# A change to a kernel

A Trainium2 kernel in Tile for eight cores. Each change is traced through the code before it is run; then its result is given, and at the end why.

## The inputs

From the reference program:

~~~python
D_MODEL = 1024
BATCH = 1
SEQ = 256
DEPTH = 1
PLE_DIM = 256
MOBA_HEADS = 8
MOBA_HEAD_DIM = 64
MOBA_BLOCK = 256
MOBA_TOPK = 3
MOBA_Q_CHUNK = 32
ROPE_THETA = 500000.0
PARTIAL_ROT = MOBA_HEAD_DIM // 4
MOBA_W = MOBA_HEADS * MOBA_HEAD_DIM
MLA_HEADS = 8
MLA_Q_LORA = 512
MLA_KV_LORA = 256
MLA_NOPE = 64
MLA_ROPE = 32
MLA_V = 64
MLA_QK = MLA_NOPE + MLA_ROPE
MLA_ROPE_THETA = 10000.0
ATTN_Q_BLOCK = 128
PEER_HEADS = 8
PEER_N_KEYS = 128
PEER_N_EXPERTS = PEER_N_KEYS * PEER_N_KEYS
PEER_KEY_DIM = 256
PEER_TOPK = 16
PEER_TOKEN_CHUNK = 128
N_BRANCH = 2
IN_SPLITS = [MOBA_W, 2 * MOBA_W, 3 * MOBA_W, 3 * MOBA_W + MLA_Q_LORA,
             3 * MOBA_W + MLA_Q_LORA + MLA_KV_LORA,
             3 * MOBA_W + MLA_Q_LORA + MLA_KV_LORA + MLA_ROPE,
             3 * MOBA_W + MLA_Q_LORA + MLA_KV_LORA + MLA_ROPE + D_MODEL]
IN_COLS = 3 * MOBA_W + MLA_Q_LORA + MLA_KV_LORA + MLA_ROPE + N_BRANCH * D_MODEL
DEEPNORM_ALPHA = (2.0 * DEPTH) ** 0.25
NEG_INF = -1e30
def setup_float32(seed: int = 0) -> dict:
    key = jax.random.key(0)
    ks = jax.random.split(key, 24)
    f32 = jnp.float32
    L, D = DEPTH, D_MODEL
    def nrm(k, shape, scale):
        return jax.random.normal(k, shape, f32) * scale
    return {
        "x": nrm(ks[0], (BATCH, SEQ, D), 1.0),
        "p": nrm(ks[1], (DEPTH, BATCH, SEQ, PLE_DIM), 1.0),
        "w_in": nrm(ks[2], (L, D, IN_COLS), D ** -0.5),
        "b_gates": nrm(ks[3], (L, N_BRANCH, D), 0.02),
        "mla_q_norm": 1.0 + nrm(ks[4], (L, MLA_Q_LORA), 0.02),
        "w_q_up": nrm(ks[5], (L, MLA_Q_LORA, MLA_HEADS * MLA_QK), MLA_Q_LORA ** -0.5),
        "mla_kv_norm": 1.0 + nrm(ks[6], (L, MLA_KV_LORA), 0.02),
        "w_kv_up": nrm(ks[7], (L, MLA_KV_LORA, MLA_HEADS * (MLA_NOPE + MLA_V)), MLA_KV_LORA ** -0.5),
        "w_branch_moba": nrm(ks[8], (L, MOBA_W, D), MOBA_W ** -0.5),
        "w_branch_mla": nrm(ks[9], (L, MLA_HEADS * MLA_V, D), (MLA_HEADS * MLA_V) ** -0.5),
        "w_out": nrm(ks[10], (L, D, D), D ** -0.5 * DEEPNORM_BETA),
        "ln1_g": 1.0 + nrm(ks[11], (L, D), 0.02),
        "ln1_b": nrm(ks[12], (L, D), 0.02),
        "peer_w_q": nrm(ks[13], (L, D, PEER_HEADS * PEER_KEY_DIM), D ** -0.5),
        "peer_sub_keys": nrm(ks[14], (L, PEER_HEADS, 2, PEER_N_KEYS, PEER_KEY_DIM // 2), (PEER_KEY_DIM // 2) ** -0.5),
        "peer_u": nrm(ks[15], (L, PEER_N_EXPERTS, D), D ** -0.5),
        "peer_v": nrm(ks[16], (L, PEER_N_EXPERTS, D), DEEPNORM_BETA),
        "w_ple_proj": nrm(ks[17], (L, PLE_DIM, D), PLE_DIM ** -0.5 * DEEPNORM_BETA),
        "w_ple_gate": nrm(ks[18], (L, D, D), D ** -0.5),
        "b_ple_gate": nrm(ks[19], (L, D), 0.02),
        "ln2_g": 1.0 + nrm(ks[20], (L, D), 0.02),
        "ln2_b": nrm(ks[21], (L, D), 0.02),
    }
def setup_float32(seed=0):
    import zlib
    import numpy as np
    out = dict(_drawn_inputs(seed))
    spreads = {}
    factors = {'b_gates': 8.0,
     'mla_q_norm': 7.383,
     'mla_kv_norm': 5.68,
     'b_ple_gate': 30.446,
     'ln2_g': 8.792,
     'ln2_b': 8.126}
    for name, (base, spread) in spreads.items():
        noise = np.random.default_rng([zlib.crc32(name.encode()), seed]).standard_normal(out[name].shape)
        drawn = base * np.exp(spread * noise) if base else spread * noise
        out[name] = __import__('jax').numpy.asarray(drawn.astype(out[name].dtype))
    for name, factor in factors.items():
        out[name] = (out[name] * factor).astype(out[name].dtype)
    return out
def setup_inputs():
    return {k: jnp.asarray(v).astype(jnp.bfloat16) for k, v in setup_float32(0).items()}
~~~

## The kernel

This version passes the check below. Parts that the changes do not touch are left out, as marked.

~~~python
import numpy as np
from concourse import mybir, bass
from concourse.kernels.custom_comms import mesh
from concourse.masks import make_identity
BF = mybir.dt.bfloat16
F32 = mybir.dt.float32
I32 = mybir.dt.int32
A = mybir.AluOpType
AF = mybir.ActivationFunctionType
AX = mybir.AxisListType
ET = mybir.EngineType
G8 = [list(range(8))]
MESH = ("core_a", "core_b", "hbm")
ALPHA = 2.0 ** 0.25
# ... lines 15 to 41 left out
def kernel(tc, ins, outs):
    nc = tc.nc
    cst_d = nc.inline_tensor(_consts(), name="cst")
    cp, sp = _rope(16, 500000.0)
    cm, sm = _rope(32, 10000.0)
    tabp_d = nc.inline_tensor(np.concatenate([cp, sp], 0), name="tabp")
    tabm_d = nc.inline_tensor(np.concatenate([cm, sm], 0), name="tabm")
    V, S, T, P = nc.vector, nc.scalar, nc.tensor, nc.gpsimd
    dma = nc.sync.dma_start
    def rows(ap, p=128):
        return ap.rearrange("(c p) n -> p c n", p=p)
    def after(inst, on):
        tc.add_manual_dep(inst.ins, on.ins.name,
                          mybir.DependencyInfo(mybir.DependencyClass.Sync, mybir.DependencyReason.DATA), reason="pace")
    def exchange(out, in_, reading=False, **word):
        with tc.collective(replica_groups=G8, shared_outs=[out], shared_ins=[in_] if reading else [], sems=1) as cc:
            (recv,) = cc.sems
            inc = cc.remote_dma_broadcast_einops(out, in_, remote_sem=recv, **word)
            trig = cc.last_trigger
            cc.wait_inc(recv, inc, acquire=[out], acquire_for_writing=[in_] if reading else [])
        return trig
# ... lines 63 to 76 stand in the diff
        for n in range(2):
            dma(out=x[:, n, :], in_=ins["x"][0, 128 * n:128 * n + 128, :])
# ... lines 79 to 97 stand in the diff
        tabp = p1.tile([128, 256], F32, name="tabp")
        P.memset(tabp[0:80, :], 0.0)
        dma(out=tabp[0:16, :], in_=tabp_d[0:16, :])
# ... lines 101 to 239 stand in the diff
                T.matmul(pqk[0:80, b, :], wqk[:, c, 80 * b:80 * b + 80], xT[:, c, :], start=c == 0, stop=c == 7)
        qk = p1.tile([64, 2, 256], BF, name="qk")
        tq = p1.tile([80, 2, 256], F32, name="tq")
# ... lines 243 to 248 stand in the diff
            T.matmul(ps[:], qT[:, 128 * n:128 * n + 128], kT[:, 0:N], start=True, stop=True)
            s = p1.tile([128, N], F32, name=f"s{nm_}{n}")
            st = p1.tile([128, 4], F32, name=f"st{nm_}{n}")
            V.tensor_tensor_reduce(s[:], ps[:], mask[n], scale, 3e38, A.add, A.min, st[:, 0:1])
            S.activation(s[:], s[:], AF.Exp, bias=st[:, 0:1], scale=-1.0, accum_out=st[:, 1:2])
            return s, st
        def flip(s, st, n, nm_):
            V.reciprocal(st[:, 2:3], st[:, 1:2])
            dg = p1.tile([128, 128], F32, name=f"dg{nm_}{n}")
            V.tensor_scalar(dg[:], idf, st[:, 2:3], None, A.mult)
            pp = mm([128, n + 1, 128])
            for k in range(n + 1):
                T.matmul(pp[:, k, :], s[:, 128 * k:128 * k + 128], dg[:], start=True, stop=True)
# ... lines 262 to 286 stand in the diff
            values(pya, 0, lambda k: va[:, k, :], pTa[n], n)
# ... lines 288 to 296 stand in the diff
                T.matmul(pg[:, b, :], wg[:, c, 128 * b:128 * b + 128], xT[:, c, :], start=c == 0, stop=c == 7)
# ... lines 298 to 333 stand in the diff
        pmx = mm([128, 256])
        for hl in range(2):
            for r in range(8):
# ... lines 337 to 408 stand in the diff
            sc2 = p2.tile([128, 4, 128], F32, name="sc2")
            tv = p2.tile([128, 4, 16], F32, name="tv")
            for k in range(4):
                V.max(tv[:, k, 0:8], scf[:, k, :])
            for k in range(4):
                V.match_replace(sc2[:, k, :], tv[:, k, 0:8], scf[:, k, :], -3e38)
            for k in range(4):
                V.max(tv[:, k, 8:16], sc2[:, k, :])
            cand = p2.tile([128, 2, NCAND], F32, name="cand")
            cand2 = p2.tile([128, 2, NCAND], F32, name="cand2")
            code = p2.tile([128, 2, NCAND], I32, name="code")
            tix = p2.tile([128, 4, 16], I32, name="tix")
            def regions(f, dst, src):
                sv = src.rearrange("p (h q) a -> p h q a", h=2)
                for (a0, na, b0, nb, o) in ((0, 2, 0, 16, 0), (2, 14, 0, 2, 32), (2, 3, 2, 3, 60)):
                    for hh in range(2):
                        f(dst[:, hh, o:o + na * nb].rearrange("p (a b) -> p a b", b=nb),
                          sv[:, hh, 0, a0:a0 + na].unsqueeze(2).to_broadcast([128, na, nb]),
                          sv[:, hh, 1, b0:b0 + nb].unsqueeze(1).to_broadcast([128, na, nb]))
            regions(lambda o, a, b: V.tensor_tensor(o, a, b, A.add), cand, tv[:])
            bv = p2.tile([128, 2, 16], F32, name="bv")
# ... lines 430 to 432 left out
            V.tensor_scalar(nb_[:], bv[:, :, 0], -1.0, None, A.mult)
            ex = p2.tile([128, 2, NCAND], F32, name="ex")
            for hh in range(2):
                S.activation(ex[:, hh, :], cand[:, hh, :], AF.Exp, bias=nb_[:, hh:hh + 1])
            S.activation(dum[:], eps[:, 0:1], AF.Gelu)
# ... lines 438 to 441 left out
            V.tensor_scalar(tix[:], tv[:].bitcast(I32), 127, None, A.bitwise_and)
            regions(lambda o, a, b: V.scalar_tensor_tensor(o, a, 128.0, b, A.mult, A.add), code, tix[:])
            for hh in range(2):
                V.scalar_tensor_tensor(ex[:, hh, :], cand[:, hh, :], bv[:, hh, 15:16], ex[:, hh, :], A.is_ge, A.mult)
            pk = p2.tile([128, 2, NCAND], I32, name="pk")
            V.scalar_tensor_tensor(pk[:], ex[:].bitcast(I32), -16384, code[:], A.bitwise_and, A.bitwise_or)
            pkf = pk[:].bitcast(F32)
            gv = p2.tile([128, 2, 16], F32, name="gv")
            for hh in range(2):
                V.max(gv[:, hh, 0:8], pkf[:, hh, :])
            for hh in range(2):
                V.match_replace(cand2[:, hh, :], gv[:, hh, 0:8], pkf[:, hh, :], -1.0)
# ... lines 454 to 471 stand in the diff
                Am = poh.tile([128, 128, 8], BF, name="Am", tag="Am")
                V.tensor_tensor(Bm[:], iota8[:], tt[:, 1, sl].unsqueeze(1).to_broadcast([128, 128, 8]), A.is_equal)
                V.tensor_tensor(Am[:], iota8[:], tt[:, 0, sl].unsqueeze(1).to_broadcast([128, 128, 8]), A.is_equal)
                V.tensor_tensor(Am[:], Am[:], tt[:, 2, sl].unsqueeze(1).to_broadcast([128, 128, 8]), A.mult)
                return Bm, Am
            gs = [p2.tile([128, 8, 16, 16], BF, name=f"gs{n}") for n in range(2)]
            gr = [p2.tile([128, 8, 16, 16], BF, name=f"gr{n}") for n in range(2)]
            W = [p2.tile([128, 16, 8, 16], BF, name=f"W{n}") for n in range(2)]
            def dense(c, oh):
                Bm, Am = oh
                for k in range(2):
                    pG = mm([128, 4, 128])
                    for b in range(4):
                        T.matmul(pG[:, b, :], Bm[:, :, 4 * k + b], Am[:, :, 4 * k + b], start=True, stop=True)
                    o = 8 * (c % 2) + 4 * k
                    S.copy(gs[c // 2][:, :, :, o:o + 4], pG[:].rearrange("p t (s i) -> p s i t", s=8))
            def send(n):
                return exchange(gr[n][:].rearrange("p r i t -> p r (i t)"), gs[n][:].rearrange("p r i t -> p r (i t)"),
                                rearrange="R P S F -> S P R F")
            def weigh(n):
# ... lines 492 to 515 stand in the diff
                after(load_v(k), t0)
            wpg = p2.tile([128, 8, 1024], BF, name="wpg")
            for k in range(2):
                after(dma(out=wpg[:, 4 * k:4 * k + 4, :], in_=rows(ins["w_ple_gate"][0, 512 * k:512 * k + 512, :])), t1)
            wpp = p2.tile([128, 2, 1024], BF, name="wpp")
# ... lines 521 to 532 stand in the diff
            for n in range(2):
                po = [mm([128, 512]) for _ in range(2)]
                for i in range(16):
                    lw = W[n][:, i].rearrange("p r t -> p (r t)")
                    for d in range(2):
                        T.matmul(po[d][:], lw, vt[:, i, 512 * d:512 * d + 512], start=i == 0, stop=i == 15)
                part = p2.tile([128, 1024], BF, name=f"part{n}")
                V.tensor_copy(part[:, 0:512], po[0][:])
                S.copy(part[:, 512:1024], po[1][:])
                mesh.tile_mesh_reducescatter_device(tc, z[64 * n:64 * n + 64, :], part[:], "R (S p) (q f) -> S (q p) f",
                                                    sizes=dict(S=8, q=4), replica_groups=G8)
            ppo = pst.tile([128, 2, 32], BF, name="ppo", tag="pt")
            for c in range(2):
                T.transpose(ppo[:, c, :], pow_[:, 128 * c:128 * c + 128], idb[0:32, 0:32])
            poT = p2.tile([128, 2, 32], BF, name="poT")
            V.tensor_copy(poT[:], ppo[:])
            ppp = mm([128, 256])
            for c in range(2):
                for q in range(4):
                    T.matmul(ppp[32 * q:32 * q + 32, :], poT[:, c, :], wpp[:, c, 256 * q:256 * q + 256], start=c == 0, stop=c == 1)
            pph = p2.tile([128, 256], F32, name="pph")
            S.mul(pph[:], ppp[:], 0.5)
            pgt = mm([128, 256])
            T.matmul(pgt[:], sel_b[:], lnr[:, 4, :], start=True, stop=False)
            pz = mm([128, 256])
            T.matmul(pz[:], perm[:], z[:], start=True, stop=True)
            r = p2.tile([128, 256], F32, name="r")
            V.scalar_tensor_tensor(r[:], h[:], ALPHA, pz[:], A.mult, A.add)
            prT = mm([128, 2, 128])
            for j in range(2):
                T.transpose(prT[:, j, :], r[:, 128 * j:128 * j + 128], idf)
            rT = p2.tile([128, 2, 128], BF, name="rT")
            V.tensor_copy(rT[:], prT[:])
            for m in range(8):
                for q in range(4):
                    T.matmul(pgt[32 * q:32 * q + 32, :], rT[:, m % 2, 32 * (m // 2):32 * (m // 2) + 32],
# ... lines 569 to 575 stand in the diff
            V.scalar_tensor_tensor(r2[:], gz[:], 1.0, r[:], A.mult, A.add, accum_out=l2[:, 0:1])
            ob = p2.tile([128, 256], BF, name="ob")
            layer_norm(ob[:], r2, l2, 2, "2", p2)
            oall = p2.tile([128, 8, 256], BF, name="oall")
            exchange(oall[:], ob[:], repeat="R p f -> S p R f")
            ov = outs[0][0].rearrange("(r t) (q f) -> q t r f", r=8, q=4)
            for q in range(4):
                dma(out=ov[q], in_=oall[32 * q:32 * q + 32])
~~~

## The check

Each version is built for the chip and then run in the instruction-level simulator with its race detector on. The run must end, and the outputs must be finite and agree with the reference within bounds. A version can fail by a data race, a semaphore race, a deadlock, NaN or inf, wrong values, a read of memory that it has not written, or a refusal by the build. The simulator fills memory that was never written with NaN and refuses most reads of bytes that still belong to an earlier tile. Tile gives a tile its slot at its first write; tiles of one tag take their slots in the order in which the code first writes them, while other ready work may be reordered; a deadlock over slots is found when the kernel is built.

## Change 1, to the kernel above

~~~diff
--- before.py
+++ after.py
@@ -63,14 +63,12 @@
     with (
         tc.manual_schedule(engines={ET.PE, ET.DVE, ET.Activation, ET.SP}),
         tc.sbuf_pool(name="p0", bufs=1) as p0,
-        tc.sbuf_pool(name="un", bufs=4) as pun,
+        tc.sbuf_pool(name="un", bufs=6) as pun,
         tc.psum_pool(name="pst", bufs=2) as pst,
         tc.psum_pool(name="psm", bufs=6) as psm,
     ):
         def mm(shape):
             return psm.tile(shape, F32, name="mm", tag="mm")
-        r1p = tc.sbuf_pool(name="r1", bufs=1)
-        r1 = r1p.__enter__()
         p1p = tc.sbuf_pool(name="p1", bufs=1)
         p1 = p1p.__enter__()
         x = p1.tile([128, 2, 1024], BF, name="x")
@@ -79,19 +77,17 @@
         win = ins["w_in"]
         wk = p1.tile([128, 8, 320], BF, name="wk")
         dma(out=wk[:, :, 0:288], in_=rows(win[0, :, 2048:2336]))
-        wkv_b = p1.tile([128, 2, 128], BF, name="wkv_b")
-        dma(out=wkv_b[:], in_=rows(ins["w_kv_up"][0]))
+        pid = nc.sync.partition_id()
+        xs = p1.tile([32, 1024], BF, name="xs")
+        dma(out=xs[:], in_=ins["x"][0, bass.ds(pid * 32, 32), :])
+        tabo = p1.tile([128, 32], F32, name="tabo")
+        dma(out=tabo[64:128, :], in_=tabm_d[:, bass.ds(pid * 32, 32)])
         gn_b = p1.tile([128, 6], BF, name="gn_b")
         dma(out=gn_b[:, 0:4], in_=ins["mla_q_norm"][0].rearrange("(c p) -> p c", p=128))
         dma(out=gn_b[:, 4:6], in_=ins["mla_kv_norm"][0].rearrange("(c p) -> p c", p=128))
         wc = p1.tile([128, 8, 512], BF, name="wc")
         for k in range(2):
             dma(out=wc[:, :, 256 * k:256 * k + 256], in_=rows(win[0, :, 1536 + 256 * k:1792 + 256 * k]))
-        pid = nc.sync.partition_id()
-        wqu_b = p1.tile([128, 4, 96], BF, name="wqu_b")
-        dma(out=wqu_b[:], in_=rows(ins["w_q_up"][0]))
-        tabm = p1.tile([128, 256], F32, name="tabm")
-        dma(out=tabm[64:128, :], in_=tabm_d[:])
         wqk = p1.tile([128, 8, 160], BF, name="wqk")
         dma(out=wqk[:, :, 0:64], in_=rows(win[0, :, bass.ds(pid * 64, 64)]))
         dma(out=wqk[:, :, 80:144], in_=rows(win[0, :, bass.ds(pid * 64 + 512, 64)]))
@@ -101,139 +97,111 @@
         dma(out=tabp[64:80, :], in_=tabp_d[16:32, :])
         wv = p1.tile([128, 8, 64], BF, name="wv")
         dma(out=wv[:], in_=rows(win[0, :, bass.ds(pid * 64 + 1024, 64)]))
+        wkv = p1.tile([128, 2, 128], BF, name="wkv")
+        dma(out=wkv[:], in_=rows(ins["w_kv_up"][0]))
+        wqu = p1.tile([128, 4, 128], BF, name="wqu")
+        dma(out=wqu[:, :, 0:96], in_=rows(ins["w_q_up"][0]))
+        tabm = p1.tile([128, 256], F32, name="tabm")
+        dma(out=tabm[64:128, :], in_=tabm_d[:])
+        idb = p0.tile([128, 128], BF, name="idb")
+        make_identity(nc, idb[:])
+        ones = p0.tile([128, 2, 128], BF, name="ones")
+        P.memset(ones[:, 0], 1.0 / 512)
+        P.memset(ones[:, 1], 1.0 / 256)
+        eps = p0.tile([128, 2], F32, name="eps")
+        P.memset(eps[:, 0:1], 1e-6)
+        P.memset(eps[:, 1:2], 1e-5)
+        dum = p0.tile([128, 1], F32, name="dum")
+        pay = p1.tile([128, 224], F32, name="pay")
+        P.memset(pay[:, 192:224], 0.0)
+        payb = pay[:].bitcast(BF)
+        P.memset(tabm[0:64, :], 1.0)
+        gn = p1.tile([128, 6], F32, name="gn")
+        P.tensor_copy(gn[:], gn_b[:])
+        P.tensor_scalar_mul(wk[:, :, 288:304], wk[:, :, 272:288], -1.0)
+        P.tensor_copy(wk[:, :, 304:320], wk[:, :, 256:272])
+        idf_t = p0.tile([128, 128], F32, name="idf")
+        make_identity(nc, idf_t[:])
+        idf = idf_t[:]
+        mask1 = p1.tile([128, 256], F32, name="mask1")
+        P.memset(mask1[:], 0.0)
+        P.affine_select(out=mask1[:, 128:256], in_=mask1[:, 128:256], compare_op=A.is_ge, fill=-1e30, base=0,
+                        pattern=[[-1, 128]], channel_multiplier=1)
+        mask = [mask1[:, 128:256], mask1[:]]
+        for o in (0, 80):
+            P.tensor_scalar_mul(wqk[:, :, o + 64:o + 72], wqk[:, :, o + 8:o + 16], -1.0)
+            P.tensor_copy(wqk[:, :, o + 72:o + 80], wqk[:, :, o:o + 8])
+        P.tensor_scalar_mul(wqu[:, :, 96:112], wqu[:, :, 80:96], -1.0)
+        P.tensor_copy(wqu[:, :, 112:128], wqu[:, :, 64:80])
+        S.activation(dum[:], eps[:, 0:1], AF.Sqrt)
+        xT = p1.tile([128, 8, 256], BF, name="xT")
+        xTo = p1.tile([128, 8, 32], BF, name="xTo")
+        for n in range(2):
+            pt = pst.tile([128, 8, 128], BF, name="pt", tag="pt")
+            for c in range(8):
+                T.transpose(pt[:, c, :], x[:, n, 128 * c:128 * c + 128], idb[:])
+            V.tensor_copy(xT[:, 0:4, 128 * n:128 * n + 128], pt[:, 0:4])
+            S.copy(xT[:, 4:8, 128 * n:128 * n + 128], pt[:, 4:8])
+        pt = pst.tile([128, 8, 32], BF, name="pto", tag="pt")
+        for c in range(8):
+            T.transpose(pt[:, c, :], xs[:, 128 * c:128 * c + 128], idb[0:32, 0:32])
+        V.tensor_copy(xTo[:], pt[:])
+        pck = mm([128, 3, 32])
+        for m in range(2):
+            for c in range(8):
+                T.matmul(pck[:, m, :], wk[:, c, 128 * m:128 * m + 128], xTo[:, c, :], start=c == 0, stop=c == 7)
+        for c in range(8):
+            T.matmul(pck[64:128, 2, :], wk[:, c, 256:320], xTo[:, c, :], start=c == 0, stop=c == 7)
+        pcq = mm([128, 4, 32])
+        for m in range(4):
+            for c in range(8):
+                T.matmul(pcq[:, m, :], wc[:, c, 128 * m:128 * m + 128], xTo[:, c, :], start=c == 0, stop=c == 7)
+        cg = p1.tile([128, 6, 32], F32, name="cg")
+        sq = p1.tile([128, 6, 32], BF, name="sq")
+        rs = p1.tile([128, 2, 32], F32, name="rs")
+        hi = payb[:, 0:192].rearrange("p (m t) -> p m t", t=32)
+        lo = payb[:, 192:384].rearrange("p (m t) -> p m t", t=32)
+        kr = p1.tile([128, 32], F32, name="kr")
+        V.tensor_tensor(kr[64:128], pck[64:128, 2, :], tabo[64:128], A.mult)
+        V.tensor_tensor(pay[64:96, 192:224], kr[64:96], kr[96:128], A.add)
+        for k, pc, m0, nm in ((1, pck, 4, 2), (0, pcq, 0, 4)):
+            S.activation(sq[:, m0:m0 + nm], pc[:, 0:nm], AF.Square)
+            V.tensor_tensor(cg[:, m0:m0 + nm], pc[:, 0:nm], gn[:, m0:m0 + nm].unsqueeze(2).to_broadcast([128, nm, 32]), A.mult)
+            ps = mm([128, 32])
+            for c in range(nm):
+                T.matmul(ps[:], ones[:, k], sq[:, m0 + c], start=c == 0, stop=c == nm - 1)
+            S.activation(rs[:, k], ps[:], AF.Sqrt, bias=eps[:, 0:1])
+            V.reciprocal(rs[:, k], rs[:, k])
+            V.tensor_tensor(cg[:, m0:m0 + nm], cg[:, m0:m0 + nm], rs[:, k].unsqueeze(1).to_broadcast([128, nm, 32]), A.mult)
+            V.tensor_copy(hi[:, m0:m0 + nm], cg[:, m0:m0 + nm])
+            V.tensor_tensor(lo[:, m0:m0 + nm], cg[:, m0:m0 + nm], hi[:, m0:m0 + nm], A.subtract)
+        S.activation(dum[:], eps[:, 0:1], AF.Exp)
+        call = p1.tile([128, 8, 224], F32, name="call")
+        callb = call[:].bitcast(BF)
+        tC = exchange(call[:], pay[:], repeat="R p f -> S p R f")
         wg = p1.tile([128, 8, 256], BF, name="wg")
-        dma(out=wg[:, :, 0:128], in_=rows(win[0, :, bass.ds(pid * 128 + 2336, 128)]))
+        after(dma(out=wg[:, :, 0:128], in_=rows(win[0, :, bass.ds(pid * 128 + 2336, 128)])), tC)
         dma(out=wg[:, :, 128:256], in_=rows(win[0, :, bass.ds(pid * 128 + 3360, 128)]))
         bg_b = p1.tile([128, 2], BF, name="bg_b")
         dma(out=bg_b[:], in_=ins["b_gates"][0].rearrange("b p -> p b"))
         wb = p1.tile([128, 8, 128], BF, name="wb")
         dma(out=wb[0:64], in_=rows(ins["w_branch_moba"][0], 64))
         dma(out=wb[64:128], in_=rows(ins["w_branch_mla"][0], 64))
-        xo_b = p1.tile([128, 256], BF, name="xo_b")
-        for q in range(4):
-            dma(out=xo_b[32 * q:32 * q + 32, :], in_=ins["x"][0, bass.ds(pid * 32, 32), 256 * q:256 * q + 256])
-        lnr = p0.tile([4, 5, 256], BF, name="lnr")
-        for k, nm in enumerate(["ln1_g", "ln1_b", "ln2_g", "ln2_b", "b_ple_gate"]):
-            dma(out=lnr[:, k, :], in_=ins[nm][0].rearrange("(q f) -> q f", q=4))
-        cst = p0.tile([128, 384], F32, name="cst")
-        dma(out=cst[:], in_=cst_d[:])
-        keys_n = p1.tile([128, 16, 128], BF, name="keys_n")
-        dma(out=keys_n[:], in_=ins["peer_sub_keys"][0].rearrange("h p n d -> n (h p) d"))
         wo = p1.tile([128, 8, 1024], BF, name="wo")
+        def load_wo(k):
+            return dma(out=wo[:, 2 * k:2 * k + 2, :], in_=rows(ins["w_out"][0, 256 * k:256 * k + 256, :]))
         for k in range(2):
-            dma(out=wo[:, 4 * k:4 * k + 4, :], in_=rows(ins["w_out"][0, 512 * k:512 * k + 512, :]))
-        wq = r1.tile([128, 8, 2048], BF, name="wq")
-        def load_wq(k):
-            return dma(out=wq[:, 2 * k:2 * k + 2, :], in_=rows(ins["peer_w_q"][0, 256 * k:256 * k + 256, :]))
+            load_wo(k)
         un = {}
         def load_u(k):
             un[k] = pun.tile([128, 2, 1024], BF, name="un", tag="un")
             return dma(out=un[k][:], in_=rows(ins["peer_u"][0, 256 * k:256 * k + 256, :]))
-        idb = p0.tile([128, 128], BF, name="idb")
-        make_identity(nc, idb[:])
-        ones = p0.tile([128, 2], BF, name="ones")
-        P.memset(ones[:, 0:1], 1.0 / 512)
-        P.memset(ones[:, 1:2], 1.0 / 256)
-        eps = p0.tile([128, 2], F32, name="eps")
-        P.memset(eps[:, 0:1], 1e-6)
-        P.memset(eps[:, 1:2], 1e-5)
-        idf_t = p0.tile([128, 128], F32, name="idf")
-        make_identity(nc, idf_t[:])
-        idf = idf_t[:]
-        P.memset(tabm[0:64, :], 1.0)
-        mask1 = p1.tile([128, 256], F32, name="mask1")
-        P.memset(mask1[:], 0.0)
-        P.affine_select(out=mask1[:, 128:256], in_=mask1[:, 128:256], compare_op=A.is_ge, fill=-1e30, base=0,
-                        pattern=[[-1, 128]], channel_multiplier=1)
-        mask = [mask1[:, 128:256], mask1[:]]
-        gn = p1.tile([128, 6], F32, name="gn")
-        P.tensor_copy(gn[:], gn_b[:])
-        P.tensor_scalar_mul(wk[:, :, 288:304], wk[:, :, 272:288], -1.0)
-        P.tensor_copy(wk[:, :, 304:320], wk[:, :, 256:272])
-        wkv = p1.tile([128, 2, 128], F32, name="wkv")
-        for c in range(2):
-            P.tensor_scalar(wkv[:, c, :], wkv_b[:, c, :], gn[:, 4 + c:5 + c], None, A.mult)
-        wqu = p1.tile([128, 4, 128], F32, name="wqu")
-        for c in range(4):
-            P.tensor_scalar(wqu[:, c, 0:96], wqu_b[:, c, :], gn[:, c:c + 1], None, A.mult)
-        P.tensor_scalar_mul(wqu[:, :, 96:112], wqu[:, :, 80:96], -1.0)
-        P.tensor_copy(wqu[:, :, 112:128], wqu[:, :, 64:80])
-        for o in (0, 80):
-            P.tensor_scalar_mul(wqk[:, :, o + 64:o + 72], wqk[:, :, o + 8:o + 16], -1.0)
-            P.tensor_copy(wqk[:, :, o + 72:o + 80], wqk[:, :, o:o + 8])
         bgh = p1.tile([128, 2], F32, name="bgh")
         P.tensor_scalar_mul(bgh[:], bg_b[:], 0.5)
         iota7 = p0.tile([128, 4, 128], I32, name="iota7")
         P.iota(iota7[:], pattern=[[0, 4], [1, 128]], base=0, channel_multiplier=0)
         iota8 = p0.tile([128, 128, 8], BF, name="iota8")
         P.iota(iota8[:], pattern=[[1, 128], [0, 8]], base=0, channel_multiplier=0, allow_small_or_imprecise_dtypes=True)
-        blk = cst[:, 0:128]
-        sel_b = p0.tile([4, 128], BF, name="sel_b")
-        P.tensor_copy(sel_b[:], cst[0:4, 128:256])
-        perm = p0.tile([128, 128], BF, name="perm")
-        P.tensor_copy(perm[:], cst[:, 256:384])
-        xo = p0.tile([128, 256], F32, name="xo")
-        P.tensor_scalar_mul(xo[:], xo_b[:], ALPHA)
-        dum = p0.tile([128, 1], F32, name="dum")
-        S.activation(dum[:], eps[:, 0:1], AF.Sqrt)
-        xT = p1.tile([128, 8, 256], BF, name="xT")
-        for n in range(2):
-            pt = pst.tile([128, 8, 128], BF, name="pt", tag="pt")
-            for c in range(8):
-                T.transpose(pt[:, c, :], x[:, n, 128 * c:128 * c + 128], idb[:])
-            V.tensor_copy(xT[:, 0:4, 128 * n:128 * n + 128], pt[:, 0:4])
-            S.copy(xT[:, 4:8, 128 * n:128 * n + 128], pt[:, 4:8])
-        cs = p1.tile([128, 6, 256], F32, name="cs")
-        sq = p1.tile([128, 6, 256], BF, name="sq")
-        def latent(d, w, o):
-            pc = mm([128, 2, 256])
-            for b in range(2):
-                for c in range(8):
-                    T.matmul(pc[:, b, :], w[:, c, o + 128 * b:o + 128 * b + 128], xT[:, c, :], start=c == 0, stop=c == 7)
-            S.activation(sq[:, 2 * d:2 * d + 2, :], pc[:], AF.Square)
-            V.tensor_copy(cs[:, 2 * d:2 * d + 2, :], pc[:])
-        latent(2, wk, 0)
-        pkr = mm([128, 256])
-        for c in range(8):
-            T.matmul(pkr[64:128, :], wk[:, c, 256:320], xT[:, c, :], start=c == 0, stop=c == 7)
-        km = p1.tile([128, 256], F32, name="km")
-        V.tensor_tensor(km[64:128], pkr[64:128], tabm[64:128], A.mult)
-        V.tensor_tensor(km[64:96], km[64:96], km[96:128], A.add)
-        psk = mm([128, 2])
-        for n in range(2):
-            for c in range(2):
-                T.matmul(psk[:, n:n + 1], sq[:, 4 + c, 128 * n:128 * n + 128], ones[:, 1:2], start=c == 0, stop=c == 1)
-        rk = p1.tile([128, 2], F32, name="rk")
-        S.activation(rk[:], psk[:], AF.Sqrt, bias=eps[:, 0:1])
-        V.reciprocal(rk[:], rk[:])
-        latent(0, wc, 0)
-        pkv = mm([128, 2, 128])
-        for n in range(2):
-            for c in range(2):
-                T.matmul(pkv[:, n, :], cs[:, 4 + c, 128 * n:128 * n + 128], wkv[:, c, :], start=c == 0, stop=c == 1)
-        kvs = p1.tile([128, 2, 128], F32, name="kvs")
-        for n in range(2):
-            V.tensor_scalar(kvs[:, n, :], pkv[:, n, :], rk[:, n:n + 1], None, A.mult)
-        latent(1, wc, 256)
-        pkT = mm([128, 2, 128])
-        for n in range(2):
-            T.transpose(pkT[0:64, n, :], kvs[:, n, 0:64], idf)
-        S.copy(km[0:64], pkT[0:64].rearrange("p a b -> p (a b)"))
-        psq = mm([128, 2])
-        for n in range(2):
-            for c in range(4):
-                T.matmul(psq[:, n:n + 1], sq[:, c, 128 * n:128 * n + 128], ones[:, 0:1], start=c == 0, stop=c == 3)
-        pqm = mm([128, 256])
-        for c in range(4):
-            T.matmul(pqm[:], wqu[:, c, :], cs[:, c, :], start=c == 0, stop=c == 3)
-        nq = p1.tile([128, 2], F32, name="nq")
-        S.activation(nq[:], psq[:], AF.Sqrt, bias=eps[:, 0:1])
-        S.activation(dum[:], eps[:, 0:1], AF.Exp)
-        V.reciprocal(nq[:], nq[:])
-        V.tensor_scalar(nq[:], nq[:], -(96.0 ** -0.5), None, A.mult)
-        qm = p1.tile([128, 256], F32, name="qm")
-        V.tensor_tensor(qm[:], pqm[:], tabm[:], A.mult)
-        V.tensor_tensor(qm[64:96], qm[64:96], qm[96:128], A.add)
         pqk = mm([128, 2, 256])
         for b in range(2):
             for c in range(8):
@@ -243,6 +211,12 @@
         S.copy(qk[:], pqk[0:64])
         V.tensor_tensor(tq[:], pqk[0:80], tabp[0:80].unsqueeze(1).to_broadcast([80, 2, 256]), A.mult)
         V.tensor_tensor(qk[0:16], tq[0:16], tq[64:80], A.add)
+        pv = mm([128, 2, 64])
+        for n in range(2):
+            for c in range(8):
+                T.matmul(pv[:, n, :], xT[:, c, 128 * n:128 * n + 128], wv[:, c, :], start=c == 0, stop=c == 7)
+        va = p1.tile([128, 2, 64], F32, name="va")
+        S.copy(va[:], pv[:])
         def score(qT, kT, n, scale, nm_):
             N = 128 * (n + 1)
             ps = mm([128, N])
@@ -262,25 +236,10 @@
             pT = p1.tile([128, n + 1, 128], F32, name=f"pT{nm_}{n}")
             (S.copy if n else V.tensor_copy)(pT[:], pp[:])
             return pT
-        def values(py, lo, vt_, pT, n):
+        def values(py, lo_, vt_, pT, n):
             for k in range(n + 1):
-                T.matmul(py[lo:lo + 64, 128 * n:128 * n + 128], vt_(k), pT[:, k, :], start=k == 0, stop=k == n)
-        aB = [score(qm[0:96, :], km[0:96, :], n, nq[:, n:n + 1], "b") for n in range(2)]
-        pv = mm([128, 2, 64])
-        for n in range(2):
-            for c in range(8):
-                T.matmul(pv[:, n, :], xT[:, c, 128 * n:128 * n + 128], wv[:, c, :], start=c == 0, stop=c == 7)
-        va = p1.tile([128, 2, 64], F32, name="va")
+                T.matmul(py[lo_:lo_ + 64, 128 * n:128 * n + 128], vt_(k), pT[:, k, :], start=k == 0, stop=k == n)
         aA = [score(qk[:, 0, :], qk[:, 1, :], n, -(64.0 ** -0.5), "a") for n in range(2)]
-        S.copy(va[:], pv[:])
-        pTb = [flip(*aB[n], n, "b") for n in range(2)]
-        pyb = mm([128, 256])
-        for n in range(2):
-            values(pyb, 64, lambda k: kvs[:, k, 64:128], pTb[n], n)
-        ysb = p1.tile([128, 256], BF, name="ysb")
-        S.copy(ysb[64:128, :], pyb[64:128, :])
-        yallb = p1.tile([128, 8, 256], BF, name="yallb")
-        exchange(yallb[64:128], ysb[64:128, :], repeat="R p f -> S p R f")
         pTa = [flip(*aA[n], n, "a") for n in range(2)]
         pya = mm([128, 256])
         for n in range(2):
@@ -288,9 +247,60 @@
         ysa = p1.tile([128, 256], BF, name="ysa")
         V.tensor_copy(ysa[0:64, :], pya[0:64, :])
         yalla = p1.tile([128, 8, 256], BF, name="yalla")
-        tY = exchange(yalla[0:64], ysa[0:64, :], repeat="R p f -> S p R f")
-        for k in range(1):
-            after(load_wq(k), tY)
+        tYa = exchange(yalla[0:64], ysa[0:64, :], repeat="R p f -> S p R f")
+        after(load_wo(2), tYa)
+        load_wo(3)
+        def lat(h_, m):
+            return callb[:, :, 192 * h_ + 32 * m:192 * h_ + 32 * m + 32]
+        pkv = mm([128, 256])
+        for c in range(4):
+            T.matmul(pkv[:], wkv[:, c % 2, :], lat(c // 2, 4 + c % 2), start=c == 0, stop=c == 3)
+        km = p1.tile([128, 256], F32, name="km")
+        S.copy(km[64:96].rearrange("p (r t) -> p r t", r=8), call[64:96, :, 192:224])
+        S.copy(km[0:64], pkv[0:64])
+        vT = p1.tile([128, 256], F32, name="vT")
+        V.tensor_copy(vT[64:128], pkv[64:128])
+        pqm = mm([128, 256])
+        for c in range(8):
+            T.matmul(pqm[:], wqu[:, c % 4, :], lat(c // 4, c % 4), start=c == 0, stop=c == 7)
+        qm = p1.tile([128, 256], F32, name="qm")
+        V.tensor_tensor(qm[:], pqm[:], tabm[:], A.mult)
+        V.tensor_tensor(qm[64:96], qm[64:96], qm[96:128], A.add)
+        aB = [score(qm[0:96, :], km[0:96, :], n, -(96.0 ** -0.5), "b") for n in range(2)]
+        pvt = mm([128, 2, 64])
+        for n in range(2):
+            T.transpose(pvt[:, n, :], vT[64:128, 128 * n:128 * n + 128], idf[64:128, 64:128])
+        vm = p1.tile([128, 2, 64], F32, name="vm")
+        S.copy(vm[:], pvt[:])
+        pTb = [flip(*aB[n], n, "b") for n in range(2)]
+        pyb = mm([128, 256])
+        for n in range(2):
+            values(pyb, 64, lambda k: vm[:, k, :], pTb[n], n)
+        ysb = p1.tile([128, 256], BF, name="ysb")
+        V.tensor_copy(ysb[64:128, :], pyb[64:128, :])
+        yallb = p1.tile([128, 8, 256], BF, name="yallb")
+        tYb = exchange(yallb[64:128], ysb[64:128, :], repeat="R p f -> S p R f")
+        lnr = p0.tile([4, 5, 256], BF, name="lnr")
+        for k, nm in enumerate(["ln1_g", "ln1_b", "ln2_g", "ln2_b", "b_ple_gate"]):
+            d = dma(out=lnr[:, k, :], in_=ins[nm][0].rearrange("(q f) -> q f", q=4))
+            if k == 0:
+                after(d, tYb)
+        cst = p0.tile([128, 384], F32, name="cst")
+        dma(out=cst[:], in_=cst_d[:])
+        xo_b = p1.tile([128, 256], BF, name="xo_b")
+        for q in range(4):
+            dma(out=xo_b[32 * q:32 * q + 32, :], in_=ins["x"][0, bass.ds(pid * 32, 32), 256 * q:256 * q + 256])
+        keys_n = p1.tile([128, 2, 128], BF, name="keys_n")
+        dma(out=keys_n[:], in_=ins["peer_sub_keys"][0, bass.ds(pid, 1)].rearrange("h p n d -> n (h p) d"))
+        wq = p1.tile([128, 8, 256], BF, name="wq")
+        dma(out=wq[:], in_=rows(ins["peer_w_q"][0, :, bass.ds(pid * 256, 256)]))
+        blk = cst[:, 0:128]
+        sel_b = p0.tile([4, 128], BF, name="sel_b")
+        P.tensor_copy(sel_b[:], cst[0:4, 128:256])
+        perm = p0.tile([128, 128], BF, name="perm")
+        P.tensor_copy(perm[:], cst[:, 256:384])
+        xo = p0.tile([128, 256], F32, name="xo")
+        P.tensor_scalar_mul(xo[:], xo_b[:], ALPHA)
         pg = mm([128, 2, 256])
         for b in range(2):
             for c in range(8):
@@ -298,36 +308,41 @@
         th = p1.tile([128, 2, 256], F32, name="th")
         for b in range(2):
             S.activation(th[:, b, :], pg[:, b, :], AF.Tanh, bias=bgh[:, b:b + 1], scale=0.5)
+        S.activation(dum[:], eps[:, 0:1], AF.Sqrt)
+        uT = p0.tile([128, 16, 8, 128], BF, name="uT")
+        def turn(i, cp):
+            pt = pst.tile([128, 8, 128], BF, name="pt", tag="pt")
+            for c in range(8):
+                T.transpose(pt[:, c, :], un[i // 2][:, i % 2, 128 * c:128 * c + 128], idb[:])
+            cp(uT[:, i], pt[:])
+        m1 = p1.tile([128, 256], F32, name="m1")
+        m2 = p1.tile([128, 256], F32, name="m2")
+        pA = mm([128, 256])
+        for r in range(8):
+            T.matmul(pA[:], wb[0:64, r, :], yalla[0:64, r, :], start=r == 0, stop=r == 7)
+        V.scalar_tensor_tensor(m1[:], th[:, 0, :], 1.0, pA[:], A.add, A.mult)
+        pB = mm([128, 256])
+        for r in range(8):
+            T.matmul(pB[:], wb[64:128, r, :], yallb[64:128, r, :], start=r == 0, stop=r == 7)
+        V.scalar_tensor_tensor(m2[:], th[:, 1, :], 1.0, pB[:], A.add, A.mult)
+        mgs = p1.tile([128, 8, 32], F32, name="mgs")
+        V.tensor_tensor(mgs[:].rearrange("p s t -> p (s t)"), m1[:], m2[:], A.add)
+        mgf = p1.tile([128, 8, 32], F32, name="mgf")
+        tM = exchange(mgf[:], mgs[:], rearrange="R P S F -> S P R F")
+        for k in range(5):
+            d = load_u(k)
+            if k == 0:
+                after(d, tM)
         lnv = p0.tile([128, 4, 256], F32, name="lnv")
         for k in range(2):
             pl = mm([128, 2, 256])
             T.matmul(pl[:], sel_b[:], lnr[:, 2 * k:2 * k + 2, :], start=True, stop=True)
             S.copy(lnv[:, 2 * k:2 * k + 2, :], pl[:])
-        keysT = p0.tile([128, 16, 128], F32, name="keysT")
-        for k in range(2):
-            pt = pst.tile([128, 8, 128], BF, name="pt", tag="pt")
-            for c in range(8):
-                T.transpose(pt[:, c, :], keys_n[:, 8 * k + c, :], idb[:])
-            V.tensor_copy(keysT[:, 8 * k:8 * k + 8, :], pt[:])
-        m1 = p1.tile([128, 256], F32, name="m1")
-        m2 = p1.tile([128, 256], F32, name="m2")
-        pB = mm([128, 256])
-        for r in range(8):
-            T.matmul(pB[:], wb[64:128, r, :], yallb[64:128, r, :], start=r == 0, stop=r == 7)
-        V.scalar_tensor_tensor(m2[:], th[:, 1, :], 1.0, pB[:], A.add, A.mult)
-        pA = mm([128, 256])
-        for r in range(8):
-            T.matmul(pA[:], wb[0:64, r, :], yalla[0:64, r, :], start=r == 0, stop=r == 7)
-        V.scalar_tensor_tensor(m1[:], th[:, 0, :], 1.0, pA[:], A.add, A.mult)
-        mgs = p1.tile([128, 8, 32], F32, name="mgs")
-        V.tensor_tensor(mgs[:].rearrange("p s t -> p (s t)"), m1[:], m2[:], A.add)
-        mgf = p1.tile([128, 8, 32], F32, name="mgf")
-        tM = exchange(mgf[:], mgs[:], rearrange="R P S F -> S P R F")
-        for k in range(1, 4):
-            after(load_wq(k), tM)
-        for k in range(2):
-            after(load_u(k), tM)
-        S.activation(dum[:], eps[:, 0:1], AF.Ln)
+        keysT = p0.tile([128, 2, 128], F32, name="keysT")
+        pt = pst.tile([128, 2, 128], BF, name="ptk", tag="pt")
+        for c in range(2):
+            T.transpose(pt[:, c, :], keys_n[:, c, :], idb[:])
+        S.copy(keysT[:], pt[:])
         mgr = p1.tile([128, 2, 8, 32], BF, name="mgr")
         V.tensor_copy(mgr[:, 0], mgf[:])
         V.tensor_tensor(mgr[:, 1], mgf[:], mgr[:, 0], A.subtract)
@@ -337,72 +352,78 @@
                 for q in range(4):
                     T.matmul(pmx[32 * q:32 * q + 32, :], mgr[:, hl, r, :], wo[:, r, 256 * q:256 * q + 256],
                              start=r == 0 and hl == 0, stop=r == 7 and hl == 1)
-        def layer_norm(out, a, st, gi, nm_, pool):
+        def layer_norm(out, a, st, gi, nm_, pool, between=None):
             junk = pool.tile([128, 256], F32, name="junk" + nm_)
-            S.activation(junk[:], a[:], AF.Square, accum_out=st[:, 1:2])
+            V.scalar_tensor_tensor(junk[:], a[:], 1.0, a[:], A.mult, A.mult, accum_out=st[:, 1:2])
             pl = mm([128, 2])
             T.matmul(pl[:], blk, st[:, 0:2], start=True, stop=True)
             V.tensor_copy(st[:, 2:4], pl[:])
             V.scalar_tensor_tensor(st[:, 4:5], st[:, 2:3], st[:, 2:3], st[:, 3:4], A.mult, A.subtract)
-            S.activation(st[:, 5:6], st[:, 4:5], AF.Ln, bias=eps[:, 1:2], scale=-1.0)
-            S.activation(st[:, 6:7], st[:, 5:6], AF.Exp, scale=-0.5)
+            S.activation(st[:, 5:6], st[:, 4:5], AF.Sqrt, bias=eps[:, 1:2], scale=-1.0)
             V.scalar_tensor_tensor(junk[:], a[:], st[:, 2:3], lnv[:, gi, :], A.subtract, A.mult)
+            V.reciprocal(st[:, 6:7], st[:, 5:6])
             V.scalar_tensor_tensor(out, junk[:], st[:, 6:7], lnv[:, gi + 1, :], A.mult, A.add)
         rr = p1.tile([128, 256], F32, name="rr")
         l1 = p1.tile([128, 8], F32, name="l1")
         V.scalar_tensor_tensor(rr[:], pmx[:], 0.5, xo[:], A.mult, A.add, accum_out=l1[:, 0:1])
         h = p0.tile([128, 256], F32, name="h")
         layer_norm(h[:], rr, l1, 0, "1", p1)
+        S.activation(dum[:], eps[:, 0:1], AF.Exp)
         phT = mm([128, 2, 128])
         for j in range(2):
             T.transpose(phT[:, j, :], h[:, 128 * j:128 * j + 128], idf)
         hT = p0.tile([128, 2, 2, 128], BF, name="hT")
         V.tensor_copy(hT[:, 0], phT[:])
-        hall = p0.tile([128, 8, 2, 128], BF, name="hall")
-        tH = exchange(hall[:].rearrange("p r j t -> p r (j t)"), hT[:, 0].rearrange("p j t -> p (j t)"),
-                      repeat="R p f -> S p R f")
+        hall = [p0.tile([128, 8, 2, 128], BF, name=f"hall{k}") for k in range(2)]
+        def share(k):
+            return exchange(hall[k][:].rearrange("p r j t -> p r (j t)"), hT[:, k].rearrange("p j t -> p (j t)"),
+                            repeat="R p f -> S p R f")
+        share(0)
         V.tensor_tensor(hT[:, 1], phT[:], hT[:, 0], A.subtract)
-        for k in range(2, 8):
-            after(load_u(k), tH)
-        qs = p0.tile([128, 16, 32], F32, name="qs")
-        for g in range(4):
-            pq = mm([128, 4, 64])
-            for m4 in range(4):
-                hp = 4 * g + m4
+        tH = share(1)
+        for k in range(5, 8):
+            d = load_u(k)
+            if k == 5:
+                after(d, tH)
+        turn(0, S.copy)
+        turn(1, S.copy)
+        turn(2, V.tensor_copy)
+        turn(3, S.copy)
+        def tokens(k, m):
+            return hall[k][:, :, m % 2, 32 * (m // 2):32 * (m // 2) + 32]
+        pq = [mm([128, 256]) for _ in range(2)]
+        for k in range(2):
+            for b in range(2):
                 for m in range(8):
-                    T.matmul(pq[:, m4, :], wq[:, m, 128 * hp:128 * hp + 128],
-                             hT[:, :, m % 2, 32 * (m // 2):32 * (m // 2) + 32], start=m == 0, stop=m == 7)
-            V.tensor_reduce(qs[:, 4 * g:4 * g + 4, :], pq[:].rearrange("p m (l t) -> p m t l", l=2), AX.X, A.add)
+                    T.matmul(pq[b][:], wq[:, m, 128 * b:128 * b + 128], tokens(k, m),
+                             start=k == 0 and m == 0, stop=k == 1 and m == 7)
+        qs = p0.tile([128, 2, 2, 8, 16], F32, name="qs")
+        for b in range(2):
+            (V.tensor_copy if b else S.copy)(qs[:, b].rearrange("p n r t -> p r n t"),
+                                             pq[b][:].rearrange("p (r n t) -> p r n t", r=8, n=2))
         psc = mm([128, 4, 128])
-        for hp4 in range(4):
-            for g in range(4):
-                T.matmul(psc[32 * g:32 * g + 32, hp4, :], qs[:, 4 * g + hp4, :], keysT[:, 4 * g + hp4, :], start=True, stop=True)
+        for b in range(2):
+            for n in range(2):
+                T.matmul(psc[:, 2 * n + b, :], qs[:, b, n].rearrange("p r t -> p (r t)"), keysT[:, b, :], start=True, stop=True)
         p1p.__exit__(None, None, None)
-        r1p.__exit__(None, None, None)
         with (
-            tc.sbuf_pool(name="r1b", bufs=1, reuse_waits="tile") as r1b,
             tc.sbuf_pool(name="p2", bufs=1, reuse_waits="tile") as p2,
             tc.sbuf_pool(name="oh", bufs=2, reuse_waits="tile") as poh,
         ):
-            vt = r1b.tile([128, 16, 1024], BF, name="vt")
+            vt = p2.tile([128, 16, 1024], BF, name="vt")
             def load_v(k):
                 return dma(out=vt[:, 4 * k:4 * k + 4, :], in_=rows(ins["peer_v"][0, 512 * k:512 * k + 512, :]))
             for k in range(2):
-                after(load_v(k), tH)
-            uT = p2.tile([128, 16, 8, 128], BF, name="uT")
+                load_v(k)
             ge = p2.tile([128, 16, 8, 2, 16], BF, name="ge")
-            def turn(i, cp):
-                pt = pst.tile([128, 8, 128], BF, name="pt", tag="pt")
-                for c in range(8):
-                    T.transpose(pt[:, c, :], un[i // 2][:, i % 2, 128 * c:128 * c + 128], idb[:])
-                cp(uT[:, i], pt[:])
             def experts(i2):
                 pa = mm([128, 2, 256])
                 for b in range(2):
                     for m in range(8):
-                        T.matmul(pa[:, b, :], uT[:, 2 * i2 + b, m, :],
-                                 hall[:, :, m % 2, 32 * (m // 2):32 * (m // 2) + 32], start=m == 0, stop=m == 7)
+                        T.matmul(pa[:, b, :], uT[:, 2 * i2 + b, m, :], tokens(0, m), start=m == 0, stop=m == 7)
                 S.activation(ge[:, 2 * i2:2 * i2 + 2].rearrange("p i r n t -> p i (r n t)"), pa[:], AF.Gelu)
+            for i in range(4, 8):
+                turn(i, S.copy)
             sc = p2.tile([128, 4, 128], I32, name="sc")
             V.scalar_tensor_tensor(sc[:], psc[:].bitcast(I32), -128, iota7[:], A.bitwise_and, A.bitwise_or)
             scf = sc[:].bitcast(F32)
@@ -454,18 +475,28 @@
             for hh in range(2):
                 V.max(gv[:, hh, 8:16], cand2[:, hh, :])
             gi = gv[:].bitcast(I32)
-            ij = p2.tile([128, 3, 2, 16], I32, name="ij")
-            V.tensor_scalar(ij[:, 2], gi, -16384, None, A.bitwise_and)
-            V.tensor_scalar(ij[:, 1], gi, 127, None, A.bitwise_and)
-            V.tensor_scalar(ij[:, 0], gi, 7, 127, A.logical_shift_right, A.bitwise_and)
+            ij = p2.tile([128, 2, 16], I32, name="ij")
+            V.tensor_scalar(ij[:], gi, 16383, None, A.bitwise_and)
             bs = p2.tile([128, 2], F32, name="bs")
-            V.tensor_reduce(bs[:], ij[:, 2].bitcast(F32), AX.X, A.add)
-            tsrc = p2.tile([128, 3, 2, 16], BF, name="tsrc")
-            V.tensor_copy(tsrc[:, 0:2], ij[:, 0:2])
+            V.tensor_reduce(bs[:], gv[:], AX.X, A.add)
             V.reciprocal(bs[:], bs[:])
-            V.tensor_tensor(tsrc[:, 2], ij[:, 2].bitcast(F32), bs[:].unsqueeze(2).to_broadcast([128, 2, 16]), A.mult)
+            V.tensor_tensor(gv[:], gv[:], bs[:].unsqueeze(2).to_broadcast([128, 2, 16]), A.mult)
+            pick = p2.tile([128, 2, 16], I32, name="pick")
+            V.scalar_tensor_tensor(pick[:], gi, -16384, ij[:], A.bitwise_and, A.bitwise_or)
+            mine = p2.tile([128, 2, 8, 16], F32, name="mine")
+            exchange(mine[0:16], pick[:].bitcast(F32), rearrange="R (S p) n k -> S p n R k", sizes=dict(S=8))
+            ptt = mm([128, 2, 16])
+            pti = ptt[:].bitcast(I32).rearrange("p n t -> p (n t)")
             tt = p2.tile([128, 3, 32], BF, name="tt")
-            V.transpose(tt[:].rearrange("p a b -> p (a b)"), tsrc[:].rearrange("p a h k -> p (a h k)"))
+            tti = p2.tile([128, 3, 32], I32, name="tti")
+            def unpack():
+                for n in range(2):
+                    T.transpose(ptt[:, n, :], mine[0:16, n].rearrange("p r k -> p (r k)"), idf[0:16, 0:16])
+                V.tensor_scalar(tti[:, 1], pti, 127, None, A.bitwise_and)
+                V.tensor_scalar(tti[:, 0], pti, 7, 127, A.logical_shift_right, A.bitwise_and)
+                V.tensor_scalar(tti[:, 2], pti, -16384, None, A.bitwise_and)
+                V.tensor_copy(tt[:, 0:2], tti[:, 0:2])
+                V.tensor_copy(tt[:, 2], tti[:, 2].bitcast(F32))
             def onehots(c):
                 sl = slice(8 * c, 8 * c + 8)
                 Bm = poh.tile([128, 128, 8], BF, name="Bm", tag="Bm")
@@ -492,24 +523,28 @@
                 for i in range(0, 16, 4):
                     V.tensor_tensor(W[n][:, i:i + 4], ge[:, i:i + 4, :, n, :],
                                     gr[n][:, :, i:i + 4, :].rearrange("p r i t -> p i r t"), A.mult)
+            for i in range(8, 10):
+                turn(i, S.copy)
             for i2 in range(4):
-                for b in range(2):
-                    turn(2 * i2 + b, S.copy)
-                if i2 > 0:
-                    experts(i2 - 1)
+                experts(i2)
+            for i in range(10, 12):
+                turn(i, S.copy)
+            unpack()
             oh0 = onehots(0)
             oh1 = onehots(1)
+            experts(4)
+            for i in range(12, 14):
+                turn(i, S.copy)
             dense(0, oh0)
-            experts(3)
+            experts(5)
             dense(1, oh1)
             t0 = send(0)
             oh2 = onehots(2)
             oh3 = onehots(3)
-            for i2 in range(4, 6):
-                for b in range(2):
-                    turn(2 * i2 + b, S.copy)
+            for i in range(14, 16):
+                turn(i, S.copy)
             dense(2, oh2)
-            experts(4)
+            experts(6)
             dense(3, oh3)
             t1 = send(1)
             for k in range(2, 4):
@@ -521,12 +556,7 @@
             after(dma(out=wpp[:], in_=rows(ins["w_ple_proj"][0])), t1)
             pow_ = p2.tile([32, 256], BF, name="pow_")
             after(dma(out=pow_[:], in_=ins["p"][0, 0]), t1)
-            experts(5)
-            for i2 in range(6, 8):
-                for b in range(2):
-                    turn(2 * i2 + b, V.tensor_copy if b else S.copy)
-            for i2 in range(6, 8):
-                experts(i2)
+            experts(7)
             weigh(0)
             weigh(1)
             z = p2.tile([128, 256], BF, name="z")
@@ -569,7 +599,7 @@
                              wpg[:, m, 256 * q:256 * q + 256], start=False, stop=m == 7)
             gz = p2.tile([128, 256], F32, name="gz")
             S.activation(gz[:], pgt[:], AF.Tanh, scale=0.5)
-            S.activation(dum[:], eps[:, 0:1], AF.Ln)
+            S.activation(dum[:], eps[:, 0:1], AF.Sqrt)
             V.scalar_tensor_tensor(gz[:], gz[:], 1.0, pph[:], A.add, A.mult)
             l2 = p2.tile([128, 8], F32, name="l2")
             r2 = p2.tile([128, 256], F32, name="r2")
~~~

### Trace

1. Hunks in order.
 - Pools: `un` goes from 4 to 6 slots; pool `r1` disappears. PSUM stays `pst` 2 + `psm` 6.
 - Loads: `xs`, `tabo` added, `pid` earlier, `wkv`/`wqu` loaded as BF without gain scaling.
 - Latents: each core computes 32 tokens (`pck`, `pcq`), normalises, splits into `hi`/`lo` in `pay`, exchanges into `call`.
 - MoBA goes first; MLA follows from `callb`, with `vT`/`vm` replacing `kvs`.
 - `wq`, `keys_n`, `keysT` shrink to one head; `uT` moves to `p0`; `m1`/`m2` reorder.
 - `layer_norm`: squares on DVE, Sqrt and reciprocal instead of Ln/Exp.
 - `hall` becomes two tiles, `share(0)`, `share(1)`; `pq`, `qs`, `psc` re-indexed.
 - `vt` moves to `p2`; `pick`, `mine`, `unpack` replace the local `V.transpose`.
 - Turns and experts are re-paced; the last `dum` uses Sqrt.

2. Is every byte of `pay` written before `tC`? F32 columns 192..223 get `P.memset`, then rows 64..95 get the roped sum. `payb` has 448 BF columns; `hi` is 0..191, `lo` 192..383, which is F32 columns 0..191. The loop writes m 4,5 and then 0..3. All 128 × 224 words are covered. `tabo` and `kr` are written and read only on 64..127.

3. PSUM bank of `pck`: group m=0 columns 0..31, m=1 columns 32..63, then partitions 64..127 columns 64..95. Does a later `start` harm the first group? The Trainium skill's PSUM page says `first_mm` clears bits over the bank and quadrants, not data. Each group ends before the next starts, so the data stay. `pc[:, 0:nm]` reads columns 0..63 for nm=2, and `pck[64:128, 2, :]` only written rows.

4. Normalisation: `ones[:, k]` is [128,128] of 1/512 or 1/256, exact in BF. `ones.T @ sq` gives the mean square on every partition, per token. k=1 pairs with `pck`, m0=4, and k=0 with `pcq`, m0=0; `gn_b` holds q gains in 0..3 and kv in 4..5. This matches, and the gain formerly in the weights is now in `cg` once.

5. `lat(h_, m)` is `callb[:, :, 192h+32m : +32]`, [128,8,32], so column r·32+t. `xs` holds rows pid·32.., so this is global token order. `pkv` trips: c=0 (hi,4), c=1 (hi,5), c=2 (lo,4), c=3 (lo,5). `pqm`: c=0 (hi,0), c=4 (lo,0), c=7 (lo,3). Operands are BF on both sides. Rope rows of `km` come from `call[64:96, :, 192:224]`, written by every sender. The score scale loses 1/rms because `cg` already holds it.

6. `T.transpose(pvt[:, n, :], vT[64:128, ...], idf[64:128, 64:128])`: input [64,128], output [128,64], and operand and identity both start at partition 64, a legal row tile. `vT` rows 0..63 are never read. `kr[64:96]` with `kr[96:128]` start in different quadrants; the skill's VectorE page names a hang for a later DVE instruction left exposed. Tile adds those waits outside critical sections, and this pair is not in one.

7. Could SP block itself? `wg` waits for `tC`; `tC` needs `wk`, `xs`, `tabo`, `gn_b`, `wc`, all issued earlier. `load_wo(2)` waits for `tYa`, needing `wqk`, `tabp`, `wv`, earlier as well. `lnr` waits for `tYb`, needing `wkv`, `wqu`, `tabm`, earlier. `bgh` on Pool depends on `bg_b`, behind `tC`; Pool is not in the manual engines, and an instruction not ready is not ordered ahead of the trigger. No cycle.

8. `un`: loads 0..4 follow `tM`, 5..7 follow `tH`. Load 5 takes slot 5; load 6 needs slot 0, released by turns 0 and 1; load 7 needs slot 1, turns 2 and 3. Those turns stand later in the text, but on PE, ACT and DVE, and need only un[0], un[1] and `pst` slots. No PE instruction ahead of them needs load 6. `load_v` follows, and needs `p1` tiles whose last readers precede. Open.

9. Layer norm: does `V.scalar_tensor_tensor(junk, a, 1.0, a, mult, mult, accum_out=...)` sum? The Trainium skill does not say which operation forms this accumulator. Printed uses have op1 add only, so they do not decide whether it follows op1; a product would give wrong variance. This remains a risk. The rest holds: st4 is mean² − E2, Sqrt with scale −1 and eps, reciprocal, then the multiply.

10. Head sharding. `hall[k]` holds feature 128m at j=m%2, q=m//2, and `tokens(k,m)` reads exactly that. `pq[b]` accumulates k=0 then k=1, starting at (0,0), stopping at (1,7), in separate banks; the two groups do not clear each other. Its columns are r·32+n·16+t. `qs[:, b, n]` is (r t)=128 columns, so `psc` has partition 16r+t and column 2n+b. `regions` reads (h q) with h=2, so hh is n and q is b. Correct.

11. `pick`: `ij` takes the low 14 bits of `gi` before `gv` is normalised in place; DVE order and the tracked dependency hold. Then the upper bits of the normalised `gv` join `ij`. The chosen weights are positive exponentials, hence normal floats for moderate score gaps. `"R (S p) n k -> S p n R k"` with S=8, p=16 sends partitions 16S.. to core S, giving `mine[t, n, head, k]`; rows 0..15 are written, and only those are read.

12. `unpack`: `mine[0:16, n]` is [16,128], `idf[0:16, 0:16]`, output [128,16]. Are the packed bits kept? The PSUM page says transposes write the input dtype uncast, and F32 is 4 bytes. The three `tti` planes are filled before `tt`; partition is (head,k), column 16n+t. `onehots(c)` takes tokens 8c.., and `dense` stores n=c//2, offset 8(c%2)+4k. Consistent.

13. `ptt` is named early but first written in `unpack`, after experts 0..3, so it holds no slot meanwhile. `mm` users then are at most `ptt`, `pa` and `pG`s, under 6.

14. Space, per partition. `p0`: uT 32768, hall 8192, lnv 4096, iotas 4096, cst 1536, keysT 1024, identities 768, ones 512, lnr 2560, sel_b and perm 512, xo and h 2048, hT 1024, qs 2048, small 64: 61248. `un` 24576. `p2`: vt 32768, ge 8192, gs/gr/W 24576, wpg 16384, wpp 4096, part 4096, oall 4096, sc/sc2 4096, candidates about 2880, mine 1024, other about 9000, plus `oh` 8192: about 119400. The sum is near 205200 against about 212800, leaving about 7.6 KB. `p1` is about 104000, smaller. The reducescatter helper's own scratch is not printed, so this margin is only partly settled.

15. Weighing. No race, cycle or unwritten read was found. Two points lie outside the printed lines: the accumulator's operation (wrong values) and helper scratch (build refusal). The riskiest new access is `T.transpose(ptt[:, n, :], mine[0:16, n]...)`, closed by the exchange's `cc.wait_inc(..., acquire=[out])` and the bit-preserving F32 transpose. The forecast is a pass.

Verdict before the run: it passes the check (chance of passing: 70 in 100).

### Result

The version passed the check.

## Why change 1 passed

A near version produced NaN or inf:

~~~text
concourse.bass_interp.WorkerFailure: Worker process crashed during simulation: 2 (exit code 1), 3 (exit code 1), 6 (exit code 1), 8 (exit code 1)
Worker 2 raised bass_rust.NonfiniteError: pay_155 has 2 nan elements, 0.003487723214285714%
(The other workers' errors are in this exception's `raised`, and on stderr.)
~~~

From that version to this one:

~~~diff
--- before.py
+++ after.py
@@ -113,6 +113,7 @@
         P.memset(eps[:, 1:2], 1e-5)
         dum = p0.tile([128, 1], F32, name="dum")
-        pay = p1.tile([128, 448], BF, name="pay")
-        P.memset(pay[:, 384:448], 0.0)
+        pay = p1.tile([128, 224], F32, name="pay")
+        P.memset(pay[:, 192:224], 0.0)
+        payb = pay[:].bitcast(BF)
         P.memset(tabm[0:64, :], 1.0)
         gn = p1.tile([128, 6], F32, name="gn")
@@ -159,9 +160,9 @@
         sq = p1.tile([128, 6, 32], BF, name="sq")
         rs = p1.tile([128, 2, 32], F32, name="rs")
-        hi = pay[:, 0:192].rearrange("p (m t) -> p m t", t=32)
-        lo = pay[:, 192:384].rearrange("p (m t) -> p m t", t=32)
+        hi = payb[:, 0:192].rearrange("p (m t) -> p m t", t=32)
+        lo = payb[:, 192:384].rearrange("p (m t) -> p m t", t=32)
         kr = p1.tile([128, 32], F32, name="kr")
         V.tensor_tensor(kr[64:128], pck[64:128, 2, :], tabo[64:128], A.mult)
-        V.tensor_tensor(pay[64:96, 384:448].bitcast(F32), kr[64:96], kr[96:128], A.add)
+        V.tensor_tensor(pay[64:96, 192:224], kr[64:96], kr[96:128], A.add)
         for k, pc, m0, nm in ((1, pck, 4, 2), (0, pcq, 0, 4)):
             S.activation(sq[:, m0:m0 + nm], pc[:, 0:nm], AF.Square)
@@ -176,5 +177,6 @@
             V.tensor_tensor(lo[:, m0:m0 + nm], cg[:, m0:m0 + nm], hi[:, m0:m0 + nm], A.subtract)
         S.activation(dum[:], eps[:, 0:1], AF.Exp)
-        call = p1.tile([128, 8, 448], BF, name="call")
+        call = p1.tile([128, 8, 224], F32, name="call")
+        callb = call[:].bitcast(BF)
         tC = exchange(call[:], pay[:], repeat="R p f -> S p R f")
         wg = p1.tile([128, 8, 256], BF, name="wg")
@@ -250,10 +252,10 @@
         load_wo(3)
         def lat(h_, m):
-            return call[:, :, 192 * h_ + 32 * m:192 * h_ + 32 * m + 32]
+            return callb[:, :, 192 * h_ + 32 * m:192 * h_ + 32 * m + 32]
         pkv = mm([128, 256])
         for c in range(4):
             T.matmul(pkv[:], wkv[:, c % 2, :], lat(c // 2, 4 + c % 2), start=c == 0, stop=c == 3)
         km = p1.tile([128, 256], F32, name="km")
-        S.copy(km[64:96].rearrange("p (r t) -> p r t", r=8), call[64:96, :, 384:448].bitcast(F32))
+        S.copy(km[64:96].rearrange("p (r t) -> p r t", r=8), call[64:96, :, 192:224])
         S.copy(km[0:64], pkv[0:64])
         vT = p1.tile([128, 256], F32, name="vT")
~~~

The place most easily broken is `pay`, which holds two kinds of data in one message: BF `hi`/`lo` values and the F32 rope sum. The near version declared it `[128, 448], BF` and wrote the sum through `.bitcast(F32)`. Each F32 word there is also two BF elements, and its lower half is arbitrary mantissa bits; eight set bits in the exponent place make a NaN or inf pattern.

The message counts exactly that view: 2 nan elements at 0.003487723214285714% is 2 of 57344 = 128 × 448. An F32 `pay` has only 128 × 224 = 28672. The count alone does not say which columns held them; the repair leaves the arithmetic as it was and passes, which puts them in the rope words seen as BF. The message does not name the instruction, likely `exchange(call[:], pay[:], ...)`.

Now `pay = p1.tile([128, 224], F32, name="pay")` gives the sum its own type. The mixed words are safe as F32 too: the upper half of each is a finite BF value, and BF shares F32's exponent field. `lat` reads only BF columns 0 to 383 of `callb`, never the rope words.

The message shows the simulator judging finiteness in BF, the dtype in which `pay` was both declared and sent; it does not show which of the two decides. A same-dtype DMA copying these bytes should leave the F32 sum intact on a chip; not run.

The trace in hindsight. The forecast was right. Step 2 came nearest to the deciding place: "All 128 × 224 words are covered" is true, but it asks only who writes the bytes, never whether each view of them is finite, so the risk that stopped the near version was not closed. Step 15 named the `mine` transpose as riskiest instead. The pass settles two open doubts for the build and simulator: the accumulator in `layer_norm` gives usable sums, and the memory fits despite unprinted helper scratch. The accumulator is not settled for a chip, where nothing was run. Step 9's accumulator was left as a guess; `blk` rests on left-out lines, and the body of the reducescatter helper is not printed.

To carry over. When a change packs BF and F32 data into one tile to be exchanged, check that the bits are finite in the dtype in which the tile is declared and sent: F32 words seen as BF can be NaN, while pairs of finite BF values seen as F32 cannot.
